# A change to a kernel

A Trainium2 kernel in raw Bass. Each change is traced through the code before it is run; then its result is given, and at the end why.

## The inputs

From the reference program:

~~~python
D_MODEL = 1024
BATCH = 1
SEQ = 256
DEPTH = 1
RET_HEADS = 4
RET_QK_DIM = 128
RET_V_DIM = 256
RET_CHUNK = 128
RET_QK_W = RET_HEADS * RET_QK_DIM
RET_V_W = RET_HEADS * RET_V_DIM
NA_HEADS = 8
NA_HEAD_DIM = 64
NA_W = NA_HEADS * NA_HEAD_DIM
GRID_W = 64
NA_WIN_ROWS = 8
NA_WIN_COLS = 16
NA_Q_BLOCK_COLS = 16
NA_K_BLOCK_COLS = 32
NA_REL_ROWS = 2 * NA_WIN_ROWS - 1
NA_REL_COLS = 2 * NA_WIN_COLS - 1
D_FF = 2816
RMS_EPS = 1e-6
ROPE_BASE = 10000.0
NEG_INF = -1e30
MIX_SPLITS = (RET_QK_W, RET_QK_W, RET_V_W, RET_V_W, NA_W, NA_W, NA_W, D_MODEL, D_MODEL)
MIX_IN_W = sum(MIX_SPLITS)
DEPTH_2 = 2
N_MIXERS = 2
N_MOBA_LAYERS = (DEPTH_2 + 1) // 2
N_DIFF_LAYERS = DEPTH_2 // 2
MOBA_HEAD_DIM = 64
MOBA_HEADS = D_MODEL // MOBA_HEAD_DIM
MOBA_BLOCK = 256
MOBA_TOPK = 3
MOBA_Q_CHUNK = 16
DIFF_HEAD_DIM = 64
DIFF_HEADS = D_MODEL // (2 * DIFF_HEAD_DIM)
DIFF_Q_BLOCK = 128
D_FF_2 = 4 * D_MODEL
ROPE_THETA = 500000.0
MOBA_ROT = MOBA_HEAD_DIM // 4
LN_EPS = 1e-5
def setup_inputs(seed=0):
    out = dict(first_inputs(seed))
    for name, value in second_inputs(seed + 1).items():
        if name != "x":
            out[name + "_2"] = value
    return out
def setup_inputs(seed=0):
    import zlib
    import numpy as np
    out = dict(_drawn_inputs(seed))
    spreads = {}
    factors = {'na_rel_bias': 8.0,
     'ffn2_post_norm': 3.357,
     'diff_lam_q1_2': 5.783,
     'diff_lam_k1_2': 4.168,
     'diff_lam_k2_2': 3.695,
     'diff_subln_g_2': 8.0}
    for name, (base, spread) in spreads.items():
        noise = np.random.default_rng([zlib.crc32(name.encode()), seed]).standard_normal(out[name].shape)
        drawn = base * np.exp(spread * noise) if base else spread * noise
        out[name] = __import__('jax').numpy.asarray(drawn.astype(out[name].dtype))
    for name, factor in factors.items():
        out[name] = (out[name] * factor).astype(out[name].dtype)
    return out
~~~

## The kernel

This version passes the check below. Parts that the changes do not touch are left out, as marked.

~~~python
from contextlib import ExitStack
import math
import numpy as np
import concourse.bass as bass
from concourse import mybir
ALU = mybir.AluOpType
ACT = mybir.ActivationFunctionType
AX = mybir.AxisListType
F32 = mybir.dt.float32
F32R = mybir.dt.float32r
U32 = mybir.dt.uint32
I32 = mybir.dt.int32
P = 128
SEQ = 256
NT = SEQ // P
D = 1024
KD = D // P
BANK = 512
# ... lines 19 to 27 left out
UNIT = 2048
RING = 6
AHEAD = 4
LEAD = 3
RET_H, RET_DK, RET_DV = 4, 128, 256
NA_H, NA_D = 8, 64
# ... lines 34 to 81 left out
def entry_quarter(b, t, h):
    return quarter(b, t, h) if b else 2 * h + t + 1
# ... lines 84 to 89 left out
C_F1, C_MIX, C_F2, C_C, C_LNG, C_LNB = 0, 8, 16, 24, 32, 64
# ... lines 91 to 108 left out
def ring_slot(u):
    return u % RING
def landed(u):
    return 32 * (u // RING + 1)
class Steps:
    def __init__(self, sem):
        self.sem, self.n = sem, 0
    def inc(self, ins):
        ins.then_inc(self.sem, 1)
        self.n += 1
    def wait(self, eng):
        eng.wait_ge(self.sem, self.n)
def two_blocks_kernel(nc, d, out):
    with ExitStack() as ctx:
        def sb(name, shape, dt=F32):
            return ctx.enter_context(nc.sbuf_tensor(name, shape, dt))
        def sem(name):
            return ctx.enter_context(nc.semaphore(name))
# ... lines 127 to 129 left out
        w_raw = sb("w_raw", [P, RING, UNIT])
        lo_w = at("lo_w", [P, RING, UNIT], w_base)
        hi_w = sb("hi_w", [P, RING, UNIT], F32R)
        x = sb("x", [P, NT, D])
        xT_both = sb("xT", [P, KD, 2, SEQ], F32R)
        xT_hi, xT_lo = xT_both[:, :, 0, :], xT_both[:, :, 1, :]
# ... lines 136 to 144 left out
        ident = sb("ident", [P, P])
# ... lines 146 to 178 left out
        ps = ctx.enter_context(nc.psum_tensor("ps", [P, 8 * BANK], F32))
        def bank(b, n=1):
            return ps[:, b * BANK:(b + n) * BANK]
# ... lines 182 to 214 left out
        vec_rows, later_rows, adab_rows = area[0:32, 0:P], area[0:64, 4608:4608 + P], area[0:96, 4608 + P:4608 + 2 * P]
# ... lines 216 to 227 left out
        ada_mlp = part(4096, 2 * UNIT)
# ... lines 229 to 232 left out
        w_hi, w_lo, w_used = sem("w_hi"), sem("w_lo"), sem("w_used")
# ... lines 234 to 241 left out
        xT_done, xT_out, xT_lo_done = sem("xT_done"), sem("xT_out"), sem("xT_lo_done")
# ... lines 243 to 248 left out
        xsq_done, rstd_x_done = sem("xsq_done"), sem("rstd_x_done")
        proj_out = sem("proj_out")
        rot_done, headT, headT_out = sem("rot_done"), sem("headT"), sem("headT_out")
        mod_landed = [sem("mod_landed0"), sem("mod_landed1")]
        mod_step = sem("mod_step")
        piece_done, mod_sums = sem("piece_done"), sem("mod_sums")
        vec_step, pool_step = sem("vec_step"), sem("pool_step")
        ld_ident, ld_x = sem("ld_ident"), [sem("ld_x0"), sem("ld_x1")]
        table_zero, still_zero = sem("table_zero"), sem("still_zero")
        first_landed, first_hi, first_lo = sem("first_landed"), sem("first_hi"), sem("first_lo")
        first_x, first_x_hi = sem("first_x"), sem("first_x_hi")
        ld_gain = sem("ld_gain")
        ld_vec, ld_vec2, ld_const, ld_row, ld_tab = sem("ld_vec"), sem("ld_vec2"), sem("ld_const"), sem("ld_row"), sem("ld_tab")
        vecT, vec_out, c_done = sem("vecT"), sem("vec_out"), sem("c_done")
        small_exp, small_in = sem("small_exp"), sem("small_in")
        exponent_done, decay_done = sem("exponent_done"), sem("decay_done")
# ... lines 265 to 277 left out
        def wait_part(eng, s, t, n):
            if (t, n) == (1, 1):
                eng.wait_ge(w_used, LAST_UNIT[s] + 1)
            elif (t, n) == (1, 0) and s in BY_UNIT:
                eng.wait_ge(w_used, LAST_UNIT[s])
            else:
                eng.wait_ge(part_done, PARTS_BEFORE[s] + 2 * t + n + 1)
        def out_part(s, t, n):
            return bank(OUT_BANK[s] + 2 * t + n)
        def tile(t):
            return slice(t * P, (t + 1) * P)
        def half_cols(h):
            return slice(h * BANK, (h + 1) * BANK)
        @block.sync
        def _(sp):
            def slot_free(u):
                if u >= RING:
                    sp.wait_ge(w_used, u + 1 - RING)
            def unit(u, src, k):
                slot_free(u)
                dst = w_raw[:, ring_slot(u), :].rearrange("p (k n) -> p k n", k=k)
                sp.dma_start(dst, src).then_inc(w_landed[ring_slot(u)], 32)
            def swiglu_in(u, w, i, half):
                slot_free(u)
                dst = w_raw[:, ring_slot(u), :].rearrange("p (k g f) -> p k g f", k=4, g=2)
                for g in range(2):
                    src = w[:, 4 * half:4 * half + 4, g, i * FF_B:(i + 1) * FF_B]
                    sp.dma_start(dst[:, :, g, :], src).then_inc(w_landed[ring_slot(u)], 16)
            def swiglu(u0, w_in, w_out):
                w_in = w_in.rearrange("(k p) (g f) -> p k g f", p=P, g=2)
                w_out = w_out.rearrange("(b k p) n -> p b k n", p=P, k=2)
                def out_unit(u, i):
                    slot_free(u)
                    dst = w_raw[:, ring_slot(u), :].rearrange("p (k n) -> p k n", k=2)
                    src = w_out[:, i:i + 1, :, :].rearrange("p b k n -> p (b k) n")
                    sp.dma_start(dst, src).then_inc(w_landed[ring_slot(u)], 32)
# ... lines 314 to 327 left out
            def mlp(u0, layer):
# ... lines 329 to 332 left out
                def up_turned(j):
                    c = N_NAT * MLP_B + j * TURN_B
                    unit(u0 + turned_up(j), w_up[:, :, c:c + TURN_B], KD)
# ... lines 336 to 360 left out
                for i in range(4):
                    square(u0 + 2 * len(QKV_BLOCKS) + i, w_out, i % 2, i // 2)
            def first_half(w, half):
                dst = w_raw[:, 0, :].rearrange("p (k g f) -> p k g f", k=4, g=2)
                w = w.rearrange("(k p) (g f) -> p k g f", p=P, g=2)
# ... lines 366 to 376 stand in the diff
                for half in range(2):
                    square(U_MIX + 2 * b + half, w_mix, MIX_COLS[name] // BANK + j, half)
            u = U_MIX + 2 * N_MIX
            w_na = d["w_na_out"][0].rearrange("(k p) n -> p k n", p=P)
            w_ret = d["w_ret_out"][0].rearrange("(k p) n -> p k n", p=P)
# ... lines 382 to 394 left out
            for t in range(NT):
                for h in range(2):
                    if (t, h) == (0, 1):
                        sp.wait_ge(side_fin, 1)
                    else:
                        sp.wait_ge(x_fin, max(2 * t + h, 1))
                    sp.dma_start(out[0, tile(t), half_cols(h)], x[:, t, half_cols(h)]).then_inc(stored, 16)
            sp.wait_ge(stored, 16 * NT * 2)
        @block.tensor
        def _(pe):
            def low_ready(u):
                pe.wait_ge(w_lo, u + 1)
# ... lines 407 to 410 left out
            def in_unit(u, lhs, c0, banks, first, last, ch=None, part=False, tiles=range(NT), middle=None):
                low_ready(u)
                rhi = hi_w[:, ring_slot(u), :].rearrange("p (k n) -> p k n", k=4)
                rlo = lo_w[:, ring_slot(u), :].rearrange("p (k n) -> p k n", k=4)
                for t in tiles:
                    for k in range(4):
# ... lines 417 to 421 left out
                        mm = three(bank(banks[t]), lhs[0][:, c, tile(t)], lhs[1][:, c, tile(t)], rhi[:, k, :],
                                   rlo[:, k, :], first and k == 0, last and k == 3)
                    if t == NT - 1:
                        mm.then_inc(w_used, 1)
                    elif part:
                        mm.then_inc(part_done, 1)
            def down_part(u, h, c0, t, n, first, last):
                rhi = hi_w[:, ring_slot(u), :].rearrange("p (k n) -> p k n", k=2)
                rlo = lo_w[:, ring_slot(u), :].rearrange("p (k n) -> p k n", k=2)
                for k in range(2):
                    mm = three(bank(2 * t + n), h[0][:, h[2] + c0 + k, tile(t)], h[1][:, h[2] + c0 + k, tile(t)],
                               rhi[:, k, half_cols(n)], rlo[:, k, half_cols(n)], first and k == 0, last and k == 1)
                return mm
            def down_unit(u, h, c0, first):
                low_ready(u)
                for t in range(NT):
                    for n in range(2):
                        mm = down_part(u, h, c0, t, n, first, False)
                mm.then_inc(w_used, 1)
            def down_tail(s, units, last_T, src, lo_done=hidT_lo):
                (u, h, c0, b), rest = units[0], units[1:]
                low_ready(u)
# ... lines 444 to 451 left out
                for (u, h, c0, b), n in order:
                    low_ready(u)
                    pe.wait_ge(lo_done, b + 1)
                    mm = down_part(u, h, c0, 0, n, False, u == units[-1][0])
                    if u == units[-1][0]:
                        mm.then_inc(part_done, 1)
                for u, h, c0, b in units:
                    mm = down_part(u, h, c0, 1, 0, False, u == units[-1][0])
                mm.then_inc(part_done, 1)
                for i, (u, h, c0, b) in enumerate(units):
                    down_part(u, h, c0, 1, 1, False, u == units[-1][0]).then_inc(w_used, 1)
                    if src is x and i < 2:
                        x_quarter_T(s + 1, 0, i, src)
                    if src is zt and i >= 1:
# ... lines 466 to 472 stand in the diff
                    pe.wait_ge(z_quarter, quarter(b - 1 - S_MOBA, t, h))
                for c in range(4):
                    off = first_chunk(c) if (b, t, h) == (0, 0, 0) else quarter_bank(b, t, h) * BANK + c * P
                    mm = pe.transpose(ps[:, off:off + P], src[:, t, (4 * h + c) * P:(4 * h + c + 1) * P], ident[:, :])
                mm.then_inc(xT_done, 1)
            def entry_unit(u, b, t, block, half, between=None):
                low_ready(u)
                if by_pairs(b, t, half):
                    pe.wait_ge(xT_lo_pair, pair_no(b, t))
                else:
                    pe.wait_ge(xT_lo_done, entry_quarter(b, t, half))
                rhi = hi_w[:, ring_slot(u), :].rearrange("p (k n) -> p k n", k=4)
                rlo = lo_w[:, ring_slot(u), :].rearrange("p (k n) -> p k n", k=4)
                for k in range(4):
                    if k == 2 and between is not None:
                        between()
                    if by_pairs(b, t, half) and k == 2:
                        pe.wait_ge(xT_lo_done, entry_quarter(b, t, half))
                    mm = three(bank(4 + 2 * block + t), xT_hi[:, 4 * half + k, tile(t)], xT_lo[:, 4 * half + k, tile(t)],
# ... lines 492 to 521 stand in the diff
                    x_quarter_T(b, 1, 0, src)
                    x_quarter_T(b, 1, 1, src)
                first_three = [(u0, 0, 0), (u0 + 1, 0, 1), (u0 + 2, 1, 0)]
                for u, block, half in first_three:
                    entry_unit(u, b, 0, block, half, second_tile_T if src is zt and block == 1 else None)
# ... lines 527 to 530 left out
            def transposes(src, col0, n, off0):
                for c in range(n):
                    for t in range(NT):
                        off = off0 + c * SEQ + t * P
                        mm = pe.transpose(ps[:, off:off + P], src[:, t, col0 + c * P:col0 + (c + 1) * P], ident[:, :])
                return mm
# ... lines 537 to 549 left out
            def later_vectors_T():
                pe.wait_ge(ld_vec2, VEC_LOADS_2)
                off = 2 * BANK
                pe.transpose(ps[:, off:off + 64], later_rows[0:64, 0:P], ident[0:64, 0:64])
                pe.transpose(ps[:, off + P:off + P + 96], adab_rows[:, :], ident[0:96, 0:96]).then_inc(vecT, 1)
            xT = (xT_hi, xT_lo)
# ... lines 556 to 584 left out
            def mlp(s, u0, b0, t0):
                def up_turned(j):
# ... lines 587 to 591 left out
                    low_ready(u)
                    whi = hi_w[:, ring_slot(u), :].rearrange("p (k f) -> p k f", k=KD)
                    wlo = lo_w[:, ring_slot(u), :].rearrange("p (k f) -> p k f", k=KD)
                    for f in range(2):
                        dst, cols = bank(pair + f), slice(f * P, (f + 1) * P)
                        for k in range(KD):
                            both = xT_both[:, k, :, :].rearrange("p s n -> p (s n)")
                            if k > 0:
                                pe.matmul(dst[:, 0:SEQ], wlo[:, k, cols], xT_hi[:, k, :], start=False, stop=False)
                            mm = pe.matmul(dst, whi[:, k, cols], both, start=k == 0, stop=k == KD - 1)
                            if k == 0:
                                pe.matmul(dst[:, 0:SEQ], wlo[:, k, cols], xT_hi[:, k, :], start=False, stop=False)
                    mm.then_inc(w_used, 1)
# ... lines 605 to 631 left out
            def idle_products(n):
                for _ in range(n):
                    pe.matmul(ps[:, 3 * BANK:3 * BANK + SEQ], piece_acc[:, 0, 0:P], piece_acc[:, 0, SEQ:2 * SEQ],
                              start=True, stop=True)
            pe.wait_ge(still_zero, 1)
            idle_products(4)
            pe.wait_ge(ld_ident, 16)
# ... lines 639 to 652 stand in the diff
            entry(U_MIX, S_MIX, x)
            def ret_scores(h):
                pe.wait_ge(headT_out, 3)
                if h >= 2:
                    pe.wait_ge(ret_p, h - 1)
                for m in range(NT):
                    off = (h % 2) * BANK + m * SEQ
                    mm = pe.matmul(ps[:, off:off + SEQ], kT[:, h, m * P:(m + 1) * P], qT[:, h, :],
                                   start=True, stop=True)
                mm.then_inc(ret_s, 1)
            def ret_outputs(h):
# ... lines 664 to 668 left out
                for t in range(NT):
                    for m in range(NT):
                        off = (2 + h % 2) * BANK + t * RET_DV
                        mm = pe.matmul(ps[:, off:off + RET_DV],
                                       ret_probs[h % 2][:, m * SEQ + t * P:m * SEQ + (t + 1) * P],
                                       v_nat[:, m, h * RET_DV:(h + 1) * RET_DV], start=m == 0, stop=m == NT - 1)
                mm.then_inc(ret_y, 1)
            def na_scores_of(pair):
# ... lines 677 to 680 left out
                for e in range(2):
                    row = slice(NA_D * e, NA_D * e + NA_D)
                    for t in range(NT):
                        off = e * BANK + t * SEQ
                        mm = pe.matmul(ps[:, off:off + SEQ], nqT[row, pair, t * P:(t + 1) * P], nkT[row, pair, :],
                                       start=True, stop=True)
                mm.then_inc(at_s, 2)
            def na_weights_T(h):
# ... lines 689 to 692 left out
                for m in range(NT):
                    for t in range(NT):
                        off = 2 * BANK + m * SEQ + t * P
                        src = na_probs[h % 2][:, t * SEQ + m * P:t * SEQ + (m + 1) * P]
                        mm = pe.transpose(ps[:, off:off + P], src, ident[:, :])
                mm.then_inc(at_t, 1)
            def na_outputs_of(pair):
# ... lines 700 to 702 left out
                for m in range(NT):
                    for e in range(2):
                        h = 2 * pair + e
                        mm = pe.matmul(ps[NA_D * e:NA_D * e + NA_D, 3 * BANK:3 * BANK + SEQ], nv[:, m, h * NA_D:(h + 1) * NA_D],
                                       na_probsT[e][:, m * SEQ:(m + 1) * SEQ], start=m == 0, stop=m == NT - 1)
                mm.then_inc(at_o, 2)
# ... lines 709 to 742 left out
            pe.wait_ge(ch_lo, CH_RET + KD)
# ... lines 744 to 762 left out
            def attention(s, u0, pb, hb, ab, ch_o, diff):
# ... lines 764 to 770 left out
                def scores(c):
# ... lines 772 to 774 left out
                    for e in range(2):
# ... lines 776 to 778 left out
                        mm = pe.matmul(ps[:, e * BANK + P:e * BANK + 3 * P], q2T[half][row, j, P:SEQ],
# ... lines 780 to 786 left out
                def weights_T(c):
# ... lines 788 to 795 left out
                    for j in range(n):
                        off = 2 * BANK + j * P
                        mm = pe.transpose(ps[:, off:off + P], src[:, j * P:(j + 1) * P], ident[:, :])
                    mm.then_inc(at_t, 1)
                def outputs(c):
# ... lines 801 to 804 left out
                    if not diff:
# ... lines 806 to 810 left out
                        for e in range(2):
                            mm = pe.matmul(ps[mine[e], off + P:off + SEQ], v2[:, 1, v_of[e]],
# ... lines 813 to 835 left out
                def last_quarter(n, t, c):
                    u = u0 + 14 + n
                    rhi = hi_w[:, ring_slot(u), :].rearrange("p (k n) -> p k n", k=4)
                    rlo = lo_w[:, ring_slot(u), :].rearrange("p (k n) -> p k n", k=4)
                    for k in range(c, c + 2):
                        if t == 0:
                            pe.wait_ge(ch_lo, ch_o + 4 + k + 1)
                        mm = three(bank(4 + n + 2 * t), xT_hi[:, 4 + k, tile(t)], xT_lo[:, 4 + k, tile(t)],
# ... lines 844 to 892 left out
        def _(act):
# ... lines 894 to 898 left out
            def split_hi_half(u, h):
                cols = slice(h * UNIT // 2, (h + 1) * UNIT // 2)
# ... lines 901 to 974 left out
            def swiglu(u0, b0, n, between=None):
                def activation(b, i):
                    act.wait_ge(w_used, u0 + 2 if i == 0 else u0 + 3 * i + 1 + (i == N_FF - 1) * -1)
                    if i >= 1:
                        act.wait_ge(hid_done, b)
                    for t in range(NT):
                        pair = 4 + 2 * (i % 2)
                        ins = act.activation(act_s[:, t, 0:FF_B], ps[:, (pair + t) * BANK:(pair + t) * BANK + FF_B],
                                             ACT.Silu, scale=rstd_x[:, t:t + 1])
                    ins.then_inc(act_done, 1)
                def hidden_hi(b, i):
                    act.wait_ge(hidT, b + 1)
                    off = (4 + 2 * (i % 2)) * BANK
                    hi, _, c0 = ffn_hT[i % 3]
                    act.activation(hi[:, c0:c0 + 2, :], ps[:, off:off + 2 * SEQ].rearrange("p (c n) -> p c n", c=2),
                                   ACT.Copy).then_inc(hidT_hi, 1)
# ... lines 991 to 1015 left out
            def mlp(u0, b0, t0):
                def activation(b, i):
                    act.wait_ge(w_used, u0 + 2 if i == 0 else u0 + 4 * i)
                    if i >= 1:
                        act.wait_ge(hid_done, b)
                    pair = 4 + 2 * (i % 2)
                    act.activation(act_s, bank(pair, 2).rearrange("p (t n) -> p t n", t=NT), ACT.Relu)\
                       .then_inc(act_done, 1)
                def hidden_hi(b, i):
                    act.wait_ge(hidT, b + 1)
                    pair = 4 + 2 * (i % 2)
                    hi, _, c0 = mlp_hT[i % 2]
                    act.activation(hi[:, c0:c0 + 4, :], bank(pair, 2).rearrange("p (c n) -> p c n", c=4),
                                   ACT.Copy).then_inc(hidT_hi, 1)
                def low_part(j):
                    act.wait_ge(w_used, u0 + turned_up(j) + 1)
                    if j >= 1:
                        act.wait_ge(up_sum, t0 + j)
                    pair = bank(4 + 2 * (j % 2), 2).rearrange("p (f s n) -> p f s n", f=2, s=2)
                    act.activation(turned_lo, pair[:, :, 1, :], ACT.Copy).then_inc(up_low, 1)
                def turned_hi(j):
                    act.wait_ge(up_sq, t0 + j + 1)
                    hi, _, c0 = turned_hT[j % 4]
                    act.activation(hi[:, c0:c0 + 2, :], turned_sq, ACT.Copy).then_inc(turned_hi_done, 1)
# ... lines 1040 to 1048 left out
                for j in range(N_TURN - 1):
                    low_part(j)
# ... lines 1051 to 1053 left out
                        split_hi(u0 + 11 + 2 * j)
                low_part(N_TURN - 1)
                split_hi(u0 + 31)
                turned_hi(N_TURN - 1)
                split_hi(u0 + 32)
# ... lines 1059 to 1069 stand in the diff
            act.wait_ge(vec_out, 1)
            act.wait_ge(xT_done, 1)
            for c in (2, 3):
                src = ps[:, first_chunk(c):first_chunk(c) + P]
                act.activation(xT_hi[:, c, tile(0)], src, ACT.Copy, scale=f1[:, c:c + 1]).then_inc(first_x_hi, 1)
            act.wait_ge(first_landed, 32)
            for k in range(2):
# ... lines 1077 to 1083 stand in the diff
            for k in range(2):
                cols = slice(k * BANK, (k + 1) * BANK)
                act.activation(hi_w[:, 1, cols], w_raw[:, 1, cols], ACT.Copy).then_inc(first_hi, 1)
            act.activation(hi_w[:, 1, UNIT // 2:UNIT], w_raw[:, 1, UNIT // 2:UNIT], ACT.Copy).then_inc(w_hi, 1)
            split_hi(2)
# ... lines 1089 to 1093 left out
            act.activation(c_act[:, :], vec_cols[:, C_C:C_C + KD], ACT.Silu).then_inc(c_done, 1)
            swiglu(U_FFN1, B_FFN1, 1, small_vectors)
            after_rms(S_FFN1, U_MIX, vec_cols[:, C_MIX:C_MIX + KD])
            def mix_out(b):
                name, j = MIX_BLOCKS[b]
                act.wait_ge(w_used, U_MIX + 2 * b + 2)
# ... lines 1100 to 1109 left out
                func = {"rg": ACT.Silu, "gr": ACT.Sigmoid, "gn": ACT.Sigmoid}.get(name, ACT.Copy)
                col = slice(j * BANK, (j + 1) * BANK)
                for t in range(NT):
                    dst = {"rq": stage[0][:, t, :], "rk": stage[1][:, t, :], "nq": stage[0][:, t, :],
                           "nk": stage[1][:, t, :], "rv": v_nat[:, t, col], "nv": nv[:, t, :],
                           "rg": silu_rg[j][:, t, :], "gr": g_ret[:, t, col], "gn": g_na[:, t, col]}[name]
                    ins = act.activation(dst, bank(4 + 2 * (b % 2) + t), func, scale=rstd_x[:, t:t + 1])
                ins.then_inc(proj_out, 1)
            u = U_MIX
            for slot in range(2 * N_MIX):
                if slot % 2 == 0 and slot >= 2:
                    mix_out(slot // 2 - 1)
                if 0 <= slot - 17 < NA_H:
# ... lines 1123 to 1126 left out
                    act.activation(na_probsT[h % 2], bank(2), ACT.Copy).then_inc(at_p, 1)
# ... lines 1128 to 1152 left out
                if 0 <= slot - 19 < NA_H and slot % 2 == 1:
                    pair = (slot - 19) // 2
                    act.wait_ge(at_o, 2 * pair + 2)
                    act.activation(hT_hi[:, pair, :], ps[:, 3 * BANK:3 * BANK + SEQ], ACT.Copy).then_inc(ch_act, 1)
# ... lines 1157 to 1169 left out
            def attention(u0, pb, hb, ab, ch_o, diff):
                def project_out(b):
                    name, j = QKV_BLOCKS[b]
                    n = 2 * j + (name == "k")
                    act.wait_ge(w_used, u0 + 2 * b + 2)
# ... lines 1175 to 1180 left out
                def weights_out(c):
# ... lines 1182 to 1185 left out
                    act.activation(dst[:, 0:n], ps[:, 2 * BANK:2 * BANK + n], ACT.Copy).then_inc(at_p, 1)
# ... lines 1187 to 1207 left out
                def modulation_rows(n):
                    act.wait_ge(mod_T, n + 1)
                    rows, off = (32, 3 * BANK + SEQ) if n else (64, 3 * BANK)
                    act.activation(mod_rows[0:rows, :], ps[0:rows, off:off + P], ACT.Copy).then_inc(mod_row, 1)
# ... lines 1212 to 1306 left out
        def _(vec):
            steps = Steps(vec_step)
# ... lines 1309 to 1317 left out
            def split_lo_half(u, h):
                cols = slice(h * UNIT // 2, (h + 1) * UNIT // 2)
                vec.wait_ge(w_hi, u + 1)
                ins = vec.tensor_tensor(lo_w[:, ring_slot(u), cols], w_raw[:, ring_slot(u), cols],
# ... lines 1322 to 1327 left out
            def chunk_los(first, n, off, hi, lo, dst0, scale=None):
                for k in range(n):
# ... lines 1330 to 1332 left out
                    if scale is None:
                        ins = vec.tensor_tensor(lo[:, dst0 + k, :], src, h, ALU.subtract)
                    else:
                        ins = vec.scalar_tensor_tensor(out=lo[:, dst0 + k, :], in0=src, scalar=scale[:, k:k + 1],
                                                       in1=h, op0=ALU.mult, op1=ALU.subtract)
                    ins.then_inc(ch_lo, 1)
            def quarter_split(b, t, h):
                src = quarter_f32[quarter_buffer(b, t, h)].rearrange("p (c n) -> p c n", c=4)
                hi, lo = xT_hi[:, 4 * h:4 * h + 4, tile(t)], xT_lo[:, 4 * h:4 * h + 4, tile(t)]
# ... lines 1342 to 1491 left out
            def hidden_lo(b, i, chunks, h):
                hi, lo, c0 = h
# ... lines 1494 to 1497 left out
            def piece_half(p, half, buf):
                vec.wait_ge(mod_landed[half], 16 * p + 16)
                acc = piece_acc[:, 0, :]
                for k in range(4):
# ... lines 1502 to 1507 left out
                    else:
                        vec.wait_ge(mod_step, KD * p + c)
                        ins = vec.scalar_tensor_tensor(out=acc, in0=row, scalar=c_act[:, c:c + 1], in1=acc,
# ... lines 1511 to 1517 left out
            def mod_columns(n, b, c0, cols):
                vec.wait_ge(mod_sums, n)
                for g in range(4):
                    rows = slice(32 * g, 32 * g + 32)
                    src = ps[rows, b * BANK:b * BANK + 4 * cols].rearrange("p (c g) -> p c g", g=4)[:, :, g]
                    ins = vec.tensor_tensor(mod_cols[rows, c0:c0 + cols], src, adab_cols[rows, c0:c0 + cols], ALU.add)
                then(ins)
            def swiglu(u0, b0, first, p0, n_pieces, between=None, sums=None):
                def product(b, i):
# ... lines 1527 to 1529 left out
                    for t in range(NT):
                        off = (4 + 2 * (i % 2) + t) * BANK + FF_B
                        ins = vec.scalar_tensor_tensor(out=hid[:, t, 0:FF_B], in0=ps[:, off:off + FF_B],
# ... lines 1533 to 1572 left out
            def mlp(u0, b0, t0, s_before, p0=None):
# ... lines 1574 to 1585 left out
                def turned_low(j):
                    hi, lo, c0 = turned_hT[j % 4]
# ... lines 1588 to 1678 left out
            vec.tensor_copy(vec_cols[:, 0:KD], ps[:, 2 * BANK:2 * BANK + KD]).then_inc(vec_out, 1)
            f1 = vec_cols[:, C_F1:C_F1 + KD]
            hi, lo = xT_hi[:, :, tile(0)], xT_lo[:, :, tile(0)]
            first = [ps[:, first_chunk(c):first_chunk(c) + P] for c in range(4)]
            def low_part(dst, src, c, high):
                return vec.scalar_tensor_tensor(out=dst, in0=src, scalar=f1[:, c:c + 1], in1=high.bitcast(F32),
                                                op0=ALU.mult, op1=ALU.subtract)
            def low_half(u, h):
                cols = slice(h * UNIT // 2, (h + 1) * UNIT // 2)
                return vec.tensor_tensor(lo_w[:, u, cols], w_raw[:, u, cols], hi_w[:, u, cols].bitcast(F32), ALU.subtract)
            vec.wait_ge(xT_done, 1)
            vec.wait_ge(vec_out, 1)
            for c in range(2):
                steps.inc(vec.tensor_scalar(hi[:, c, :], first[c], f1[:, c:c + 1], None, ALU.mult))
            steps.wait(vec)
            low_part(lo[:, 0, :], first[0], 0, hi[:, 0, :])
            low_part(lo[:, 1, :], first[1], 1, hi[:, 1, :]).then_inc(first_x, 1)
# ... lines 1696 to 1719 stand in the diff
            vec.wait_ge(vecT, 2)
            vec.tensor_copy(vec_cols[:, KD:32], ps[:, 3 * BANK + KD:3 * BANK + 32]).then_inc(vec_out, 1)
            split_lo(2)
            x_factor(1)
# ... lines 1724 to 1729 left out
            for slot in range(2 * N_MIX):
                if 0 <= slot - 15 < NA_H:
# ... lines 1732 to 1741 left out
                    then(vec.scalar_tensor_tensor(out=na_scores, in0=bank(h % 2), scalar=-NA_D ** -0.5,
# ... lines 1743 to 1756 left out
                if slot in (2, 4):
# ... lines 1758 to 1761 left out
                    for t in range(NT):
# ... lines 1763 to 1771 left out
                        ins = vec.tensor_tensor(b, tm[2], tm[3], ALU.add)
# ... lines 1773 to 1804 left out
                if slot in (16, 18):
# ... lines 1806 to 1808 left out
                    col = slice(j * BANK, (j + 1) * BANK)
                    vec.tensor_tensor(y_nat[:, :, col], y_nat[:, :, col], silu_rg[j], ALU.mult).then_inc(gated, 1)
# ... lines 1811 to 1819 left out
            cols = [slice(0, BANK), slice(BANK, 2 * BANK)]
            chunk_los(CH_RET, KD, lambda k: k * SEQ, xT_hi, xT_lo, 0)
            split_lo(u + AHEAD)
            for n in range(2):
                vec.wait_ge(w_used, u + n + 1)
# ... lines 1825 to 1829 left out
            def merge(n):
                vec.wait_ge(w_used, u + 4 + 2 * n)
# ... lines 1832 to 1846 left out
            def attention(u0, pb, hb, ab, ch_o, diff):
# ... lines 1848 to 1882 left out
                def combine(c):
                    vec.wait_ge(at_e, ab + c + 1)
                    vec.wait_ge(at_t, ab + c)
                    first, second = total[:, c % 4, 0:NT], total[:, c % 4, NT:2 * NT]
# ... lines 1887 to 1891 left out
                    for t, cols in enumerate([slice(0, P), slice(P, 3 * P)]):
                        ins = vec.scalar_tensor_tensor(out=probs_w[:, cols], in0=probs[c % 2][:, 3 * P:6 * P][:, cols],
# ... lines 1894 to 1896 left out
                def shares(c):
# ... lines 1898 to 1902 left out
                    for t, cols in enumerate([slice(0, P), slice(P, 3 * P)]):
                        n = (t + 1) * P
                        ins = vec.tensor_tensor(both[:, :, cols], both[:, :, cols],
# ... lines 1906 to 1937 left out
                def outputs(c):
# ... lines 1939 to 1945 left out
                    else:
                        vec.wait_ge(ch_act, ch_o + c + 1)
                        hi, lo = (hT_hi, hT_lo) if c < 4 else (xT_hi, xT_lo)
# ... lines 1949 to 2036 left out
            attention(U_DIFF, PB_DIFF, 8, NA_H + 8, CH_DIFF_O, True)
            after_ln(S_DIFF, U_MLP2)
            mlp(U_MLP2, B_MLP2, T_MLP2, S_DIFF)
            finish()
        @block.gpsimd
# ... lines 2042 to 2047 stand in the diff
            def row(dst, src):
                pool.dma_start(dst, src.to_broadcast([P, D])).then_inc(ld_row, 16)
            ada = [d["ada_w_2"][layer].rearrange("(k p) n -> p k n", p=P) for layer in range(2)]
            def modulation(p0, n, buf):
                for p in range(p0, p0 + n):
                    layer, i = p // (N_PIECE // 2), p % (N_PIECE // 2)
                    for half in range(2):
                        if p >= 1:
                            pool.wait_ge(mod_step, KD * (p - 1) + 4 * half + 4)
                        dst = buf[:, half * UNIT:(half + 1) * UNIT].rearrange("p (k n) -> p k n", k=4)
# ... lines 2058 to 2083 left out
            def bias_of(h):
                if h >= 2:
                    pool.wait_ge(at_m, h - 1)
                for r in range(GRID_R):
                    src = bass.AP(tensor=rel_dram.tensor, offset=(h * REL_USED + GRID_R - 1 - r) * GRID * P + GRID - 1,
                                  ap=[[P - 1, GRID], [GRID * P, GRID_R], [1, GRID]])
                    rows = slice((r % 2) * GRID, (r % 2 + 1) * GRID)
# ... lines 2091 to 2093 left out
            pool.wait_ge(mod_step, KD * PIECES[0])
# ... lines 2095 to 2102 left out
            pool.wait_ge(xT_lo_done, quarter(S_FFN2, 1, 1))
# ... lines 2104 to 2129 left out
            pool.tensor_tensor(z, z, row_g[:, half_cols(1)], ALU.mult).then_inc(side_gated, 1)
            pool.wait_ge(side_gated, 1)
            pool.tensor_tensor(x[:, 0, half_cols(1)], z, row_b[:, half_cols(1)], ALU.add).then_inc(side_fin, 1)
def _tables():
    tok = np.arange(SEQ)
    tables = {"ident": np.eye(P, dtype=np.float32), "quad": np.tile(np.eye(32, dtype=np.float32), (4, 4))}
# ... lines 2136 to 2166 left out
~~~

## The check

Each version is built for the chip and then run in the instruction-level simulator with its race detector on. The run must end, and the outputs must be finite and agree with the reference within bounds. A version can fail by a data race, a semaphore race, a deadlock, NaN or inf, wrong values, a read of memory that it has not written, or a refusal by the build. The simulator fills memory that was never written with NaN and refuses most reads of bytes that still belong to an earlier tile.

## Change 1, to the kernel above

~~~diff
--- before.py
+++ after.py
@@ -366,11 +366,14 @@
                 for g in range(2):
                     sp.dma_start(dst[:, 2 * half:2 * half + 2, g, :], w[:, 2 * half:2 * half + 2, g, 0:FF_B])\
                         .then_inc(w_landed[0] if half else first_landed, 16)
-            sp.dma_start(ident[:, :], d["ident"]).then_inc(ld_ident, 16)
-            for t in range(NT):
-                sp.dma_start(x[:, t, :], d["x"][0, tile(t), :]).then_inc(ld_x[t], 16)
+            def quarter_in(t, h):
+                sp.dma_start(x[:, t, half_cols(h)], d["x"][0, tile(t), half_cols(h)]).then_inc(ld_x[t], 16)
+            quarter_in(0, 0)
             first_half(d["ffn1_w_in"][0], 0)
+            quarter_in(1, 0)
             first_half(d["ffn1_w_in"][0], 1)
+            quarter_in(0, 1)
+            quarter_in(1, 1)
             swiglu(U_FFN1, d["ffn1_w_in"][0], d["ffn1_w_out"][0])
             w_mix = d["w_mix_in"][0].rearrange("(k p) n -> p k n", p=P)
             for b, (name, j) in enumerate(MIX_BLOCKS):
@@ -466,7 +469,7 @@
                         x_quarter_T(s + 1, 0, i - 1, src)
             def x_quarter_T(b, t, h, src):
                 if b == 0:
-                    pe.wait_ge(ld_x[t], 16)
+                    pe.wait_ge(ld_x[t], 16 * (h + 1))
                 elif b - 1 in RMS_STAGES:
                     pe.wait_ge(x_quarter, quarter(b - 1, t, h))
                 else:
@@ -492,30 +495,60 @@
                                rhi[:, k, :], rlo[:, k, :], half == 0 and k == 0, half == 1 and k == 3)
                 if t == NT - 1:
                     mm.then_inc(w_used, 1)
-            def opening_unit(u):
-                rhi = hi_w[:, ring_slot(u), :].rearrange("p (k n) -> p k n", k=4)
-                rlo = lo_w[:, ring_slot(u), :].rearrange("p (k n) -> p k n", k=4)
+            def opening_parts(u):
+                return [w[:, ring_slot(u), :].rearrange("p (k n) -> p k n", k=4) for w in (hi_w, lo_w)]
+            def by_high(u, t, k):
+                c, rhi = 4 * u + k, opening_parts(u)[0]
+                pe.matmul(bank(4 + t), xT_hi[:, c, tile(t)], rhi[:, k, :], start=c == 0, stop=False)
+                pe.matmul(bank(4 + t), xT_lo[:, c, tile(t)], rhi[:, k, :], start=False, stop=False)
+            def by_low(u, t, k):
+                c, rlo = 4 * u + k, opening_parts(u)[1]
+                return pe.matmul(bank(4 + t), xT_hi[:, c, tile(t)], rlo[:, k, :], start=False, stop=c == KD - 1)
+            def first_unit():
+                pe.wait_ge(first_x, 1)
+                pe.wait_ge(first_hi, 1)
+                by_high(0, 0, 0)
+                x_quarter_T(0, 1, 0, x)
+                pe.wait_ge(first_hi, 2)
+                by_high(0, 0, 1)
+                pe.wait_ge(first_lo, 1)
+                by_low(0, 0, 0)
+                by_low(0, 0, 1)
+                pe.wait_ge(xT_lo_done, 1)
+                pe.wait_ge(first_hi, 3)
+                by_high(0, 0, 2)
+                pe.wait_ge(w_hi, 1)
+                by_high(0, 0, 3)
+                x_quarter_T(0, 0, 1, x)
+                pe.wait_ge(first_x, 2)
+                by_high(0, 1, 0)
+                by_high(0, 1, 1)
+                x_quarter_T(0, 1, 1, x)
+                pe.wait_ge(xT_lo_done, 2)
+                by_high(0, 1, 2)
+                by_high(0, 1, 3)
+                by_low(0, 1, 0)
+                by_low(0, 1, 1)
+                low_ready(0)
                 for t in range(NT):
-                    if (u, t) == (0, 0):
-                        pe.wait_ge(first_x, 1)
-                    else:
-                        pe.wait_ge(xT_lo_done, entry_quarter(0, t, u))
+                    for k in (2, 3):
+                        mm = by_low(0, t, k)
+                mm.then_inc(w_used, 1)
+            def second_unit():
+                for t in range(NT):
+                    pe.wait_ge(xT_lo_done, entry_quarter(0, t, 1))
                     for k in range(4):
                         if t == 0 and k < 2:
-                            pe.wait_ge(first_hi, 2 * u + k + 1)
+                            pe.wait_ge(first_hi, 4 + k)
                         if t == 0 and k == 2:
-                            pe.wait_ge(w_hi, u + 1)
-                            pe.wait_ge(xT_lo_done, entry_quarter(0, 0, u))
-                        c = 4 * u + k
-                        pe.matmul(bank(4 + t), xT_hi[:, c, tile(t)], rhi[:, k, :], start=c == 0, stop=False)
-                        pe.matmul(bank(4 + t), xT_lo[:, c, tile(t)], rhi[:, k, :], start=False, stop=False)
-                pe.wait_ge(first_lo, u + 1)
+                            pe.wait_ge(w_hi, 2)
+                        by_high(1, t, k)
+                pe.wait_ge(first_lo, 2)
                 for t in range(NT):
                     for k in range(4):
                         if t == 0 and k == 2:
-                            low_ready(u)
-                        c = 4 * u + k
-                        mm = pe.matmul(bank(4 + t), xT_hi[:, c, tile(t)], rlo[:, k, :], start=False, stop=c == KD - 1)
+                            low_ready(1)
+                        mm = by_low(1, t, k)
                 mm.then_inc(w_used, 1)
             def entry(u0, b, src):
                 def second_tile_T():
@@ -639,14 +672,11 @@
             pe.wait_ge(ld_gain, 16)
             pe.transpose(ps[:, 2 * BANK:2 * BANK + KD], vec_rows[0:KD, :], ident[0:KD, 0:KD]).then_inc(vecT, 1)
             x_quarter_T(0, 0, 0, x)
-            x_quarter_T(0, 1, 0, x)
-            x_quarter_T(0, 0, 1, x)
-            x_quarter_T(0, 1, 1, x)
-            idle_products(1)
+            idle_products(3)
+            first_unit()
             pe.wait_ge(ld_vec, VEC_LOADS)
             pe.transpose(ps[:, 3 * BANK:3 * BANK + 32], vec_rows[0:32, :], ident[0:32, 0:32]).then_inc(vecT, 1)
-            for u in range(2):
-                opening_unit(u)
+            second_unit()
             for t in range(NT):
                 entry_unit(U_FFN1 + 2, 0, t, 1, 0)
             swiglu(S_FFN1, U_FFN1, B_FFN1, None)
@@ -1059,11 +1089,8 @@
                 if u0 == U_MLP1:
                     split_hi(u0 + 33)
                     split_hi(u0 + 34)
-            def vector(dst, src, landed_sem):
-                act.dma_start(dst, src).then_inc(landed_sem, 16)
-            for col, name in ((C_F1, "ffn1_pre_norm"), (C_MIX, "mix_pre_norm"), (C_F2, "ffn2_pre_norm"), (C_C, "c_2")):
-                vector(vec_rows[col:col + KD, :], d[name].rearrange("o (k p) -> (o k) p", p=P),
-                       ld_gain if col == C_F1 else ld_vec)
+            act.dma_start(ident[:, :], d["ident"]).then_inc(ld_ident, 16)
+            act.dma_start(vec_rows[0:KD, :], d["ffn1_pre_norm"].rearrange("o (k p) -> (o k) p", p=P)).then_inc(ld_gain, 16)
             act.wait_ge(table_zero, 2)
             act.activation(table_in[:, 1:2], table_in[:, 0:1], ACT.Copy)
             f1 = vec_cols[:, C_F1:C_F1 + KD]
@@ -1077,7 +1104,9 @@
                 cols = slice(k * BANK, (k + 1) * BANK)
                 act.activation(hi_w[:, 0, cols], w_raw[:, 0, cols], ACT.Copy).then_inc(first_hi, 1)
             act.wait_ge(w_landed[0], 32)
-            act.activation(hi_w[:, 0, UNIT // 2:UNIT], w_raw[:, 0, UNIT // 2:UNIT], ACT.Copy).then_inc(w_hi, 1)
+            for k, done in ((2, first_hi), (3, w_hi)):
+                cols = slice(k * BANK, (k + 1) * BANK)
+                act.activation(hi_w[:, 0, cols], w_raw[:, 0, cols], ACT.Copy).then_inc(done, 1)
             quarter_out(0, 0, 1, f1)
             quarter_out(0, 1, 1, f1)
             act.wait_ge(w_landed[ring_slot(1)], landed(1))
@@ -1696,24 +1725,26 @@
             vec.wait_ge(first_x_hi, 2)
             low_part(lo[:, 2, :], first[2], 2, hi[:, 2, :]).then_inc(xT_out, 1)
             low_part(lo[:, 3, :], first[3], 3, hi[:, 3, :]).then_inc(xT_lo_done, 1)
+            vec.wait_ge(first_hi, 2)
+            low_half(0, 0).then_inc(first_lo, 1)
             vec.wait_ge(xT_done, 2)
             hi, lo = xT_hi[:, :, tile(1)], xT_lo[:, :, tile(1)]
             second = [bank(quarter_bank(0, 1, 0))[:, c * P:(c + 1) * P] for c in range(4)]
-            for c in range(4):
+            for c in (0, 1):
                 steps.inc(vec.tensor_scalar(hi[:, c, :], second[c], f1[:, c:c + 1], None, ALU.mult))
             steps.wait(vec)
-            for c in range(4):
-                ins = low_part(lo[:, c, :], second[c], c, hi[:, c, :])
-                if c == 2:
-                    ins.then_inc(xT_out, 1)
-            ins.then_inc(xT_lo_done, 1)
-            vec.wait_ge(first_hi, 2)
-            low_half(0, 0).then_inc(first_lo, 1)
+            low_part(lo[:, 0, :], second[0], 0, hi[:, 0, :])
+            low_part(lo[:, 1, :], second[1], 1, hi[:, 1, :]).then_inc(first_x, 1)
+            for c in (2, 3):
+                steps.inc(vec.tensor_scalar(hi[:, c, :], second[c], f1[:, c:c + 1], None, ALU.mult))
+            steps.wait(vec)
+            low_part(lo[:, 2, :], second[2], 2, hi[:, 2, :]).then_inc(xT_out, 1)
+            low_part(lo[:, 3, :], second[3], 3, hi[:, 3, :]).then_inc(xT_lo_done, 1)
             vec.wait_ge(w_hi, 1)
             low_half(0, 1).then_inc(w_lo, 1)
             quarter_split(0, 0, 1)
             quarter_split(0, 1, 1)
-            vec.wait_ge(first_hi, 4)
+            vec.wait_ge(first_hi, 5)
             low_half(1, 0).then_inc(first_lo, 1)
             vec.wait_ge(w_hi, 2)
             low_half(1, 1).then_inc(w_lo, 1)
@@ -2042,6 +2073,8 @@
         def _(pool):
             def vector(dst, src):
                 pool.dma_start(dst, src).then_inc(ld_vec2, 16)
+            for col, name in ((C_MIX, "mix_pre_norm"), (C_F2, "ffn2_pre_norm"), (C_C, "c_2")):
+                pool.dma_start(vec_rows[col:col + KD, :], d[name].rearrange("o (k p) -> (o k) p", p=P)).then_inc(ld_vec, 16)
             pool.memset(rel[:, :], 0.0).then_inc(rel_zero, 1)
             def const(dst, src):
                 pool.dma_start(dst, src).then_inc(ld_const, 16)
~~~

### Trace

1. The diff, hunk by hunk.
 - SP: the `ident` load leaves. Each `x[:, t, :]` load becomes two half-column loads on `ld_x[t]`, interleaved with `first_half`.
 - `x_quarter_T`, b == 0: the wait becomes `16 * (h + 1)`.
 - PE: `opening_unit` becomes `by_high`, `by_low`, `first_unit` and `second_unit`, on banks 4 and 5, with `first_x`, `first_hi`, `first_lo`, `w_hi`, `xT_lo_done` and `w_used`.
 - PE opening: three of the transposes move into `first_unit`, `idle_products(3)` replaces 1, and the second `vecT` transpose moves after `first_unit`.
 - ACT queue: the `ident` and gain loads; the other vectors leave.
 - ACT: the second half of unit 0 is split into k = 2 (`first_hi`) and k = 3 (`w_hi`).
 - DVE: `low_half(0, 0)` moves up; tile 1 splits into chunk pairs with a second `first_x`; a wait of 4 becomes 5.
 - Pool: three `ld_vec` loads.

2. The x loads. Per t, SP issues `quarter_in(t, 0)` and later `quarter_in(t, 1)`, each `.then_inc(ld_x[t], 16)`. The SP order is x(0,0), four weight DMAs' worth of `first_half` calls split around x(1,0), then x(0,1), x(1,1). The bytes are disjoint: columns 0..511 and 512..1023. No wait is printed between these issues, so both DMAs of one t can be in flight together.

3. Their reader. `x_quarter_T(0, 0, 0, x)` executes `pe.wait_ge(ld_x[0], 16)` and transposes columns 0..511 of tile 0. Must 16 come from `quarter_in(0, 0)`? The total of `ld_x[0]` is now 32, and the second DMA starts without waiting for the PE or for the first load. The Trainium skill's DMA page says that a DMA's 16 is made of up to 16 separate engine completions, that completion is not FIFO per issuing engine, and that two DMAs in flight on one semaphore can meet the first threshold with a mixture of increments. So a value of 16 may hold, say, 12 increments of the first and 4 of the second. The wait for 16 can be met while part of x(0,0) is unlanded.

4. Does anything else order it? The second load would need to be issued after the PE consumed 16, or after SP waited for 16. SP runs `quarter_in(0, 0)`, `first_half(.., 0)`, `quarter_in(1, 0)`, `first_half(.., 1)`, `quarter_in(0, 1)`; the printed body of `first_half` has only `dma_start` calls after its views. No wait stands between. Intervening DMAs make the mixture less likely but order nothing. The same holds for `ld_x[1]`: x(1,0) and x(1,1) share it, and the PE waits 16 for h = 0. The wait of 32 for h = 1 is sound, because 32 is the total.

5. Do other shared semaphores in the opening have this shape? `first_landed` takes two DMAs of 16 and is waited at 32. `w_landed[0]` takes two and is waited at 32. Its next use, unit 6, stands behind `slot_free(6)`, which waits for `w_used` 1. `mod_landed[half]` waits `16 * p + 16`, but the next Pool load waits for `mod_step`, reached only after consumption. `stored` waits for its total. Those waits are exact totals or are gated by consumption; `ld_x[t]` at 16 is neither.

6. PE, ACT and DVE counts of unit 0. ACT gives `first_hi` 1 and 2 after `first_landed` 32, then `first_hi` 3 and `w_hi` 1 after `w_landed[0]` 32. PE waits `first_hi` 1, 2, 3 and `w_hi` 1 before k = 0, 1, 2, 3. DVE gives `first_x` 1 and `xT_lo_done` 1, then waits `first_hi` 2 and gives `first_lo` 1. PE's `by_low(0, 0, 0)` waits for `first_lo` 1. These match.

7. Can a cycle form? DVE next waits for `xT_done` 2, from `x_quarter_T(0, 1, 0)`, which PE issues right after `by_high(0, 0, 0)`, before its wait on `first_lo`. Then `first_x` 2 releases PE, and `xT_lo_done` 2 follows. `low_ready(0)` needs `w_lo` 1, which DVE gives after `w_hi` 1, already given. ACT's `quarter_out(0, 0, 1)` needs the third quarter, which PE issues after `w_hi` 1, and ACT gave that before entering `quarter_out`. The cycle suspicion closes.

8. Unit 1. ACT's `first_hi` for k = 0, 1 are now increments 4 and 5. PE waits `4 + k` and DVE waits 5, both correct. `xT_lo_done` 3 and 4 come from the two `quarter_split` calls. The transpose order stays (0,0), (1,0), (0,1), (1,1), so `entry_quarter` = 2h + t + 1 still names them.

9. Accumulation. Among the products of `by_high` and `by_low`, each bank 4 + t gets `start` only at c = 0, from `by_high(0, t, 0)`, the first of them in that bank. The lows of unit 0 are k = 0, 1 for t = 0, the same for t = 1, then k = 2, 3 for both: eight, none missing. Unit 1 supplies the rest. Transposes run in between. Would one clear bits in bank 4 or 5? `quarter_bank` and `first_chunk` are left out, so their banks cannot be checked. For t = 1, bank 5 now starts after `first_x` 2 rather than `xT_lo_done` 2, before chunks 2 and 3 of (1,0) are read; this matters only if that quarter lies in bank 5, which is not shown.

10. DVE tile 1. Chunks 0 and 1 are written high, `steps.wait` follows, the lows follow, and the second low raises `first_x`. Chunks 2 and 3 repeat this, but their lows raise `xT_out` and `xT_lo_done` instead. `first_x` is waited at 1 and 2 with increments from one engine in order; PE's 2 covers the highs and lows of chunks 0 and 1, and its wait for `xT_lo_done` 2 covers those of chunks 2 and 3.

11. Small loads. `ident` and the gain each have one DMA and a wait of 16. `ld_vec` receives three Pool DMAs, 48 in total, where three from ACT came before, so `VEC_LOADS` keeps its meaning. The second `vecT` increment still precedes unit 1, and DVE waits for `vecT` 2 after `w_lo` 2, with no circular need. The idle products use bank 3 before that transpose, all in PE order.

12. Weighing. The counts and the order of the engines hold. The first fault met is the first wait for x: `ld_x[0]` at 16 can be met by increments of either of two unordered DMAs, and `ld_x[1]` repeats it. A checker of semaphores should report this on any schedule, before a value goes wrong. An unprinted wait on `ld_x[t]` for a whole row, or an unseen bank overlap, could add a data race, but nothing printed shows one. The forecast is a semaphore race.

Verdict before the run: it fails with a semaphore race (chance of passing: 13 in 100).

### Result

The version failed with a semaphore race.

~~~text
SemaphoreRace: PE (I-515) waits for semaphore $151 ld_x0 >= 16, which can be met by SP (I-55) (incremented it to 16) and also by SP (I-61) (incremented it to 32): on hardware the wait may pass after either.
~~~

## Trying a fix

Step 3 found this fault. The message's wait `ld_x0 >= 16` is its h = 0 wait in `x_quarter_T`; I-55 and I-61 are `quarter_in(0, 0)` and `quarter_in(0, 1)`. Each half needs its own semaphore, likewise for `ld_x1`.

~~~diff
--- before.py
+++ after.py
@@ -255,4 +255,5 @@
         vec_step, pool_step = sem("vec_step"), sem("pool_step")
         ld_ident, ld_x = sem("ld_ident"), [sem("ld_x0"), sem("ld_x1")]
+        ld_left = [sem("ld_left0"), sem("ld_left1")]
         table_zero, still_zero = sem("table_zero"), sem("still_zero")
         first_landed, first_hi, first_lo = sem("first_landed"), sem("first_hi"), sem("first_lo")
@@ -368,5 +369,8 @@
                         .then_inc(w_landed[0] if half else first_landed, 16)
             def quarter_in(t, h):
-                sp.dma_start(x[:, t, half_cols(h)], d["x"][0, tile(t), half_cols(h)]).then_inc(ld_x[t], 16)
+                if h == 1:
+                    sp.wait_ge(ld_left[t], 16)
+                landed_sem = ld_x[t] if h == 1 else ld_left[t]
+                sp.dma_start(x[:, t, half_cols(h)], d["x"][0, tile(t), half_cols(h)]).then_inc(landed_sem, 16)
             quarter_in(0, 0)
             first_half(d["ffn1_w_in"][0], 0)
@@ -470,5 +474,5 @@
             def x_quarter_T(b, t, h, src):
                 if b == 0:
-                    pe.wait_ge(ld_x[t], 16 * (h + 1))
+                    pe.wait_ge(ld_x[t] if h == 1 else ld_left[t], 16)
                 elif b - 1 in RMS_STAGES:
                     pe.wait_ge(x_quarter, quarter(b - 1, t, h))
~~~

Each of the four semaphores now receives one DMA's 16, so every wait for 16 has one source. SP issues a right half only after the left half landed, so `ld_x[t]` at 16 covers the whole row for any left-out reader, which likely still waits for 16. SP waits on nothing that PE must supply, so no cycle forms. Two more semaphores should fit. The main risk is a PSUM or count fault that the first one hid. Chance of passing: 80 in 100.

The patched version passed the check.

The run shows that one semaphore per half load, together with the SP wait, closes the race; it does not separate the two, and it was not run on a chip. "Each half needs its own semaphore" is stricter than the rule: the right half's increments are also safe on one shared semaphore if SP issues that load only after the left half's 16 have arrived. The patch cures the fault but adds more order than the printed readers need: `sp.wait_ge(ld_left[t], 16)` gives up the overlap of the two halves of a tile and holds back later SP loads. That wait serves left-out readers, a guess. "SP waits on nothing that PE must supply" holds for this wait only: `slot_free` waits for `w_used`.

## Why change 1 failed

The deciding rule is on the Trainium skill's page on DMA: each engine's share posts its own +1, so two DMAs in flight on one semaphore can fill a threshold before the first has landed. A chip could therefore transpose stale x (not run on a chip). Before the change each `ld_x[t]` had one load, so 16 was its whole total.

The trace in hindsight. The forecast was right. Steps 3 and 4 decided it: the wait of 16 against a total of 32, and no wait between the two issues on SP. Recounted: `first_hi` reaches 5, `first_x` 2, `ld_vec` 48, and unit 0 has eight low products; all agree.

Step 9 rested on left-out lines (`quarter_bank`, `first_chunk`). The patched version keeps that PE order and those banks, so the check found no fault there; for a chip that doubt stays open. The same pass covers the orders of steps 6 to 8 in the simulator. Step 12 named no second definite fault beyond `ld_x[1]`, which the patched version mends too.

To carry over. When a change splits one DMA into several that share a semaphore, check each wait below the total. It is safe if the next DMA is issued only after that wait has passed, or after the increments that it counts have arrived. Otherwise give the pieces separate semaphores, or let the reader wait for the total.
